# Reordering of the ScalarE and VectorE work in the attention steps, the RG-LRU quads (last one peeled) and the LRU tail

A Trainium2 kernel in raw Bass, reviewed for correctness before it was run.

## The reference

~~~python
import math
import jax, jax.numpy as jnp
from jax import lax
import numpy as np
D_MODEL = 2048
BATCH = 1
SEQ = 256
DEPTH = 2
CHUNK = 64
N_MIXERS = 2
HEAD_DIM = 64
N_HEADS = D_MODEL // HEAD_DIM
N_KV_HEADS = N_HEADS // 8
GROUP = N_HEADS // N_KV_HEADS
WINDOW = 128
WINDOW_CHUNKS = WINDOW // CHUNK
QKV_DIM = (N_HEADS + 2 * N_KV_HEADS) * HEAD_DIM
ROPE_THETA = 10000.0
LRU_WIDTH = D_MODEL
GATE_BLOCKS = 8
GATE_BLOCK_W = LRU_WIDTH // GATE_BLOCKS
CONV_WIDTH = 4
LRU_C = 8.0
D_FF = 4 * D_MODEL
NORM_EPS = 1e-6
NEG_INF = -1e30
kernel_name = "hybrid_swa_sink_rglru_sqrelu_trunk"
def rms_norm(x, g):
    xf = x.astype(jnp.float32)
    y = xf * lax.rsqrt(jnp.mean(xf * xf, axis=-1, keepdims=True) + NORM_EPS)
    return (y * g.astype(jnp.float32)).astype(x.dtype)
def rope(x, pos):
    half = x.shape[-1] // 2
    freqs = ROPE_THETA ** (-jnp.arange(half, dtype=jnp.float32) / half)
    ang = pos[:, None] * freqs[None, :]
    cos = jnp.cos(ang)[None, :, None, :]
    sin = jnp.sin(ang)[None, :, None, :]
    xf = x.astype(jnp.float32)
    x1, x2 = xf[..., :half], xf[..., half:]
    out = jnp.concatenate([x1 * cos - x2 * sin, x2 * cos + x1 * sin], axis=-1)
    return out.astype(x.dtype)
def swa_sink_attention(h, w_qkv, b_qkv, sinks, w_o, b_o):
    B, S, _ = h.shape
    nc = S // CHUNK
    qkv = h @ w_qkv + b_qkv
    q = qkv[..., : N_HEADS * HEAD_DIM].reshape(B, S, N_HEADS, HEAD_DIM)
    k = qkv[..., N_HEADS * HEAD_DIM: (N_HEADS + N_KV_HEADS) * HEAD_DIM].reshape(B, S, N_KV_HEADS, HEAD_DIM)
    v = qkv[..., (N_HEADS + N_KV_HEADS) * HEAD_DIM:].reshape(B, S, N_KV_HEADS, HEAD_DIM)
    pos = jnp.arange(S, dtype=jnp.float32)
    q = rope(q, pos)
    k = rope(k, pos)
    qb = q.reshape(B, nc, CHUNK, N_KV_HEADS, GROUP, HEAD_DIM)
    pad = ((0, 0), (WINDOW_CHUNKS - 1, 0), (0, 0), (0, 0), (0, 0))
    kp = jnp.pad(k.reshape(B, nc, CHUNK, N_KV_HEADS, HEAD_DIM), pad)
    vp = jnp.pad(v.reshape(B, nc, CHUNK, N_KV_HEADS, HEAD_DIM), pad)
    k_band = jnp.concatenate([kp[:, j:j + nc] for j in range(WINDOW_CHUNKS)], axis=2)
    v_band = jnp.concatenate([vp[:, j:j + nc] for j in range(WINDOW_CHUNKS)], axis=2)
    key_chunk = (jnp.arange(nc)[:, None] - (WINDOW_CHUNKS - 1)
                 + (jnp.arange(WINDOW_CHUNKS * CHUNK) // CHUNK)[None, :])
    valid = (key_chunk >= 0)[None, :, None, None, None, :]
    scale = 1.0 / math.sqrt(HEAD_DIM)
    scores = jnp.einsum('bcqkgd,bcskd->bckgqs', qb.astype(jnp.float32),
                        k_band.astype(jnp.float32)) * scale
    scores = jnp.where(valid, scores, NEG_INF)
    sink = sinks.astype(jnp.float32).reshape(N_KV_HEADS, GROUP)[None, None, :, :, None, None]
    sink = jnp.broadcast_to(sink, scores.shape[:-1] + (1,))
    probs = jax.nn.softmax(jnp.concatenate([scores, sink], axis=-1), axis=-1)[..., :-1]
    out = jnp.einsum('bckgqs,bcskd->bcqkgd', probs.astype(v.dtype), v_band)
    out = out.reshape(B, S, N_HEADS * HEAD_DIM)
    return out @ w_o + b_o
def rglru_block(h, w_in, b_in, conv_w, conv_b, gate_a_w, gate_a_b, gate_x_w, gate_x_b, lam, w_out, b_out):
    B, S, _ = h.shape
    proj = h @ w_in + b_in
    y_br = jax.nn.gelu(proj[..., :LRU_WIDTH], approximate=True)
    x_br = proj[..., LRU_WIDTH:]
    xp = jnp.pad(x_br, ((0, 0), (CONV_WIDTH - 1, 0), (0, 0)))
    xc = conv_b
    for tap in range(CONV_WIDTH):
        xc = xc + xp[:, tap:tap + S] * conv_w[tap]
    xh = xc.reshape(B, S, GATE_BLOCKS, GATE_BLOCK_W)
    r = jax.nn.sigmoid((jnp.einsum('bsnd,nde->bsne', xh, gate_a_w).reshape(B, S, LRU_WIDTH)
                        + gate_a_b).astype(jnp.float32))
    i = jax.nn.sigmoid((jnp.einsum('bsnd,nde->bsne', xh, gate_x_w).reshape(B, S, LRU_WIDTH)
                        + gate_x_b).astype(jnp.float32))
    log_a = -LRU_C * r * jax.nn.softplus(-lam.astype(jnp.float32))
    a = jnp.exp(log_a)
    mult = jnp.sqrt(-jnp.expm1(2.0 * log_a))
    u = mult * (i * xc.astype(jnp.float32))
    def step(carry, inp):
        a_t, u_t = inp
        carry = a_t * carry + u_t
        return carry, carry
    h0 = jnp.zeros((B, LRU_WIDTH), jnp.float32)
    _, hs = lax.scan(step, h0, (jnp.swapaxes(a, 0, 1), jnp.swapaxes(u, 0, 1)))
    hs = jnp.swapaxes(hs, 0, 1).astype(h.dtype)
    return (hs * y_br) @ w_out + b_out
def sqrelu_mlp(h, w_up, w_down):
    return jnp.square(jax.nn.relu(h @ w_up)) @ w_down
def setup_inputs(seed: int = 0) -> dict:
    key = jax.random.key(seed)
    ks = iter(jax.random.split(key, 32))
    n_a = (DEPTH + N_MIXERS - 1) // N_MIXERS
    n_b = DEPTH // N_MIXERS
    f32 = jnp.float32
    def nrm(shape, fan_in):
        return jax.random.normal(next(ks), shape, f32) * (fan_in ** -0.5)
    def small(shape, s=0.01):
        return jax.random.normal(next(ks), shape, f32) * s
    x = jax.random.normal(next(ks), (BATCH, SEQ, D_MODEL), f32)
    mix_norm = 1.0 + small((DEPTH, D_MODEL), 0.05)
    mlp_norm = 1.0 + small((DEPTH, D_MODEL), 0.05)
    final_norm = 1.0 + small((D_MODEL,), 0.05)
    a_w_qkv = nrm((n_a, D_MODEL, QKV_DIM), D_MODEL)
    a_b_qkv = small((n_a, QKV_DIM))
    a_sinks = jax.random.normal(next(ks), (n_a, N_HEADS), f32) * 0.5
    a_w_o = nrm((n_a, N_HEADS * HEAD_DIM, D_MODEL), N_HEADS * HEAD_DIM)
    a_b_o = small((n_a, D_MODEL))
    b_w_in = nrm((n_b, D_MODEL, 2 * LRU_WIDTH), D_MODEL)
    b_b_in = small((n_b, 2 * LRU_WIDTH))
    b_conv_w = nrm((n_b, CONV_WIDTH, LRU_WIDTH), CONV_WIDTH)
    b_conv_b = small((n_b, LRU_WIDTH))
    b_gate_a_w = nrm((n_b, GATE_BLOCKS, GATE_BLOCK_W, GATE_BLOCK_W), GATE_BLOCK_W)
    b_gate_a_b = small((n_b, LRU_WIDTH))
    b_gate_x_w = nrm((n_b, GATE_BLOCKS, GATE_BLOCK_W, GATE_BLOCK_W), GATE_BLOCK_W)
    b_gate_x_b = small((n_b, LRU_WIDTH))
    u = jax.random.uniform(next(ks), (n_b, LRU_WIDTH), f32, 0.9, 0.999)
    base = u ** (1.0 / LRU_C)
    b_lambda = jnp.log(base) - jnp.log1p(-base)
    b_w_out = nrm((n_b, LRU_WIDTH, D_MODEL), LRU_WIDTH)
    b_b_out = small((n_b, D_MODEL))
    mlp_w_up = nrm((DEPTH, D_MODEL, D_FF), D_MODEL)
    mlp_w_down = nrm((DEPTH, D_FF, D_MODEL), D_FF)
    return {"x": x, "mix_norm": mix_norm, "mlp_norm": mlp_norm, "final_norm": final_norm,
            "a_w_qkv": a_w_qkv, "a_b_qkv": a_b_qkv, "a_sinks": a_sinks, "a_w_o": a_w_o, "a_b_o": a_b_o,
            "b_w_in": b_w_in, "b_b_in": b_b_in, "b_conv_w": b_conv_w, "b_conv_b": b_conv_b,
            "b_gate_a_w": b_gate_a_w, "b_gate_a_b": b_gate_a_b, "b_gate_x_w": b_gate_x_w,
            "b_gate_x_b": b_gate_x_b, "b_lambda": b_lambda, "b_w_out": b_w_out, "b_b_out": b_b_out,
            "mlp_w_up": mlp_w_up, "mlp_w_down": mlp_w_down}
def reference(x, mix_norm, mlp_norm, final_norm, a_w_qkv, a_b_qkv, a_sinks, a_w_o, a_b_o,
              b_w_in, b_b_in, b_conv_w, b_conv_b, b_gate_a_w, b_gate_a_b, b_gate_x_w, b_gate_x_b,
              b_lambda, b_w_out, b_b_out, mlp_w_up, mlp_w_down):
    h = x
    for layer in range(DEPTH):
        j = layer // N_MIXERS
        hn = rms_norm(h, mix_norm[layer])
        if layer % N_MIXERS == 0:
            mix = swa_sink_attention(hn, a_w_qkv[j], a_b_qkv[j], a_sinks[j], a_w_o[j], a_b_o[j])
        else:
            mix = rglru_block(hn, b_w_in[j], b_b_in[j], b_conv_w[j], b_conv_b[j],
                              b_gate_a_w[j], b_gate_a_b[j], b_gate_x_w[j], b_gate_x_b[j],
                              b_lambda[j], b_w_out[j], b_b_out[j])
        h = h + mix
        h = h + sqrelu_mlp(rms_norm(h, mlp_norm[layer]), mlp_w_up[layer], mlp_w_down[layer])
    return rms_norm(h, final_norm)
_drawn_inputs = setup_inputs
def setup_inputs(seed=0):
    import zlib
    import numpy as np
    out = dict(_drawn_inputs(seed))
    spreads = {}
    factors = {'a_b_qkv': 3.539,
     'a_sinks': 8.0,
     'a_b_o': 3.611,
     'b_b_in': 3.978,
     'b_conv_b': 3.937,
     'b_gate_a_b': 64.0,
     'b_gate_x_b': 29.208,
     'b_b_out': 8.0}
    for name, (base, spread) in spreads.items():
        noise = np.random.default_rng([zlib.crc32(name.encode()), seed]).standard_normal(out[name].shape)
        drawn = base * np.exp(spread * noise) if base else spread * noise
        out[name] = __import__('jax').numpy.asarray(drawn.astype(out[name].dtype))
    for name, factor in factors.items():
        out[name] = (out[name] * factor).astype(out[name].dtype)
    return out
~~~

## The kernel before

This version passed the check below.

Parts that the change does not touch are left out, as marked.

~~~python
from contextlib import ExitStack, contextmanager
import numpy as np
import concourse.bass as bass
from concourse import mybir
F32 = mybir.dt.float32
F32R = mybir.dt.float32r
ALU = mybir.AluOpType
ACT = mybir.ActivationFunctionType
AX_X = mybir.AxisListType.X
PART = 128
TOK = 256
D = 2048
KT = D // PART
HEADS = 32
KV_HEADS = 4
HD = 64
D_FF = 4 * D
GROUPS = D_FF // D
GATE_BLOCKS = 8
TAPS = 4
EPS = 1e-6
NEG_BIG = -1e30 * 8.0
SCALE = HD ** -0.5
CH_KT = 4
PAIR_N = 256
CHUNKS = KT // CH_KT
WARM_UP = 17
SLOTS = 2 * CHUNKS
Q_QKV = (HEADS + 2 * KV_HEADS) * HD // 512
Q_WO = D // 512
Q_MLP = GROUPS * 2 * (D // 512)
Q_IN = 2 * D // 512
QB_QKV = 0
QB_WO = QB_QKV + Q_QKV
QB_MLP0 = QB_WO + Q_WO
QB_IN = QB_MLP0 + Q_MLP
QB_OUT = QB_IN + Q_IN
QB_MLP1 = QB_OUT + Q_WO
QUADS = QB_MLP1 + Q_MLP
PAIRS = D // PAIR_N
MID_ATT = 0
MID_MLP0 = MID_ATT + PAIRS
MID_LRU = MID_MLP0 + GROUPS * PAIRS
MID_MLP1 = MID_LRU + PAIRS
VEC = {}
# ... lines 46 to 51 left out
VEC_N = _at
def late_done(q):
    return q * SLOTS + 7
class Count:
# ... lines 56 to 61 left out
    def value(self):
        return self.fixed if self.moving is None else self.moving + self.fixed
@contextmanager
def repeat(eng, start, stop, count=None, per_turn=0):
    if count is None:
        with eng.Fori(start, stop) as i:
# ... lines 68 to 70 left out
    with eng.Fori(start, stop) as i:
        turn = (i - start) * per_turn if start else i * per_turn
        count.moving = turn if moving is None else moving + turn
        yield i
        assert count.fixed - fixed == per_turn, (count.fixed - fixed, per_turn)
    count.moving = moving
    count.fixed = fixed + (stop - start) * per_turn
def build(nc, x_l, vec_d, const_d, w_qkv, w_o, w_in, ga_w, gx_w, w_out, w_up, w_down, out_l):
# ... lines 79 to 88 left out
    with ctx:
        def sb(name, shape, dt=F32, at=ctx):
            return at.enter_context(nc.sbuf_tensor(name, shape, dt))
        def sem(name):
            return ctx.enter_context(nc.semaphore(name))
# ... lines 94 to 114 left out
        vcur = sb("vcur", [PART, 2, 4, 2 * HD], F32R, att)
        before = ExitStack()
        first_sq = sb("first_sq", [PART, KT, TOK], F32, before)
        before.close()
        vraw = sb("vraw", [PART, KV_HEADS, 4, HD], F32, att)
        qz = sb("qz", [PART, 2, 4, 192], F32R, att)
# ... lines 121 to 151 left out
        ps = ctx.enter_context(nc.psum_tensor("ps", [PART, 4, 512], F32))
        aux = ctx.enter_context(nc.psum_tensor("aux", [PART, 4, 512], F32))
# ... lines 154 to 204 left out
        def _(sp):
# ... lines 206 to 245 left out
            load_lru(0)
            with sp.Fori(1, GATE_BLOCKS) as n:
                load_lru(n)
            with sp.Fori(0, Q_WO) as i:
                load_quad(i + QB_OUT, out_v, 0, i * 512)
            load_mlp(QB_MLP1, 1)
            for j in range(PAIRS):
# ... lines 253 to 269 left out
        def _(act):
            step = Count(act_step)
            def split_hi(q, half_i, s, used=None):
                slot = half_i * CHUNKS + s
# ... lines 274 to 279 left out
            def next_hi(q, half_i, s):
                split_hi(q, 1, s) if half_i == 0 else split_hi(q + 1, 0, s)
            def copy_half(q, half_i, bias=None, done=None):
                act.wait_ge(wts_used, (q * 2 + half_i + 1) * CHUNKS if done is None else done)
                if not (isinstance(q, int) and q == 0 and half_i == 0):
                    act.wait_ge(psum_free, q * 2 + half_i)
# ... lines 286 to 332 left out
            def first_squares(pairs):
                for j in pairs:
                    nc.scalar.activation(first_sq[:, 2 * j:2 * j + 2, :], h_pair(j), ACT.Square
                                         ).then_inc(sq_ready, 1)
            def roped_hi(j):
                act.wait_ge(roped, j + 2)
                if not (isinstance(j, int) and j == 0):
# ... lines 340 to 369 left out
                nc.scalar.activation(v_twice(0), vraw[:, g, :, :].unsqueeze(2).to_broadcast([PART, 4, 2, HD]), ACT.Copy
                                     ).then_inc(vcur_hi, 1)
            for s, squares in enumerate(((0, 1, 2), (3, 4, 5), (6, 7))):
                next_hi(0, 0, s)
                first_squares(squares)
            copy_half(0, 0)
            next_hi(0, 0, 3)
            next_hi(0, 1, 0)
            next_hi(0, 1, 1)
            next_hi(0, 1, 2)
            root(0)
            copy_half(0, 1)
            next_hi(0, 1, 3)
            act.wait_ge(vec_loaded, 16)
            qkv_bias(0, 16, u[:, 0, :], u[:, 1, :], rope_in)
            next_hi(1, 0, 0)
            qkv_bias(1, 18, vt[:, 0, HD:HD + TOK], vt[:, 1, HD:HD + TOK], vt_ready)
            next_hi(1, 0, 1)
            act.wait_ge(zeros_set, 3)
            act.wait_ge(roped, 1)
            act.wait_ge(kswapped, 1)
            for head, side, src in key_places:
                last = nc.scalar.activation(key_out(0, head, side), src, ACT.Copy, scale=head_rows[:, side:side + 1])
            last.then_inc(k_hi, 1)
            next_hi(1, 0, 2)
            copy_half(1, 0)
            q_bias(0)
            next_hi(1, 0, 3)
            roped_hi(0)
            for s in range(3):
                next_hi(1, 1, s)
            copy_half(1, 1)
            next_hi(1, 1, 3)
            q_bias(1)
            nc.scalar.activation(rms[:, 0:1], eps[:, :], ACT.Exp)
            softmax_exp(0, 0)
            softmax_exp(0, 1)
            roped_hi(1)
            def attention_step(q, half_i, j):
                for s in range(3):
                    next_hi(q, half_i, s)
                pt_split_hi(j - 1)
                if half_i == 0:
                    act.wait_ge(v_read, 1)
                    vcur_split_hi(q - 2)
                copy_half(q, half_i)
                next_hi(q, half_i, 3)
                q_bias(j + 1)
                softmax_exp(j, 0)
                softmax_exp(j, 1)
                att_hi(j - 1)
                roped_hi(j + 1)
            attention_step(2, 0, 1)
            attention_step(2, 1, 2)
            with act.Fori(3, Q_QKV) as q:
                attention_step(q, 0, q * 2 - 3)
                attention_step(q, 1, q * 2 - 2)
            last = PAIRS - 1
            vcur_split_hi(KV_HEADS - 1)
            next_hi(QB_WO, 0, 0)
            next_hi(QB_WO, 0, 1)
            softmax_exp(last, 0, late_prob)
            pt_split_hi(last - 1)
            softmax_exp(last, 1, late_prob)
            next_hi(QB_WO, 0, 2)
            late_hi(QB_WO)
            att_hi(last - 1)
            pt_split_hi(last, xs)
            after_late_hi(QB_WO, 0)
            att_hi(last)
            after_late_hi(QB_WO, 1)
            after_late_hi(QB_WO, 2)
            late_residuals(QB_WO, "b_o", (1, "mlp0"))
            def residual_step(q, half_i, j, bias=None, norm=None):
                for s in range(3):
                    next_hi(q, half_i, s)
                residual(q, half_i, j, bias, norm)
                next_hi(q, half_i, 3)
            with act.Fori(1, Q_WO) as i:
                residual_step(i + QB_WO, 0, i * 2, ("b_o", i * 2), (1, "mlp0"))
                residual_step(i + QB_WO, 1, i * 2 + 1, ("b_o", i * 2 + 1), (1, "mlp0"))
            def up_step(q, half_i, j, relus, norm=None):
                for s in range(3):
                    next_hi(q, half_i, s)
                if norm is not None:
                    root(norm)
                copy_half(q, half_i)
                act.wait_ge(relu_ready, relus + 1)
                nc.scalar.activation(mid[:, 0, bass.ds(j * 2, 2), :], u[:, :, :], ACT.Square).then_inc(mid_hi, 1)
                next_hi(q, half_i, 3)
            def mlp(base, norm, gain, relus):
                def up_quad(q, i, r, norm=None):
                    up_step(q, 0, i * 2, r, norm)
                    up_step(q, 1, i * 2 + 1, r + 1)
                up_quad(base, 0, relus, norm)
                with act.Fori(1, 4) as i:
                    up_quad(i + base, i, i * 2 + relus)
                with act.Fori(0, 4) as i:
                    residual_step(i + (base + 4), 0, i * 2)
                    residual_step(i + (base + 4), 1, i * 2 + 1)
                with act.Fori(1, GROUPS - 1) as g:
                    with act.Fori(0, 4) as i:
# ... lines 472 to 491 left out
                    last = nc.scalar.activation(g_i[:, b, :], aux[:, 1, b * TOK:(b + 1) * TOK], ACT.Sigmoid,
                                                bias=col("gx_b", n * 2 + b))
                last.then_inc(sig_done, 1)
            def decay_tanh(n):
                act.wait_ge(sig_done, n + 1)
                for b in range(2):
                    nc.scalar.activation(th[:, b, :], g_r[:, b, :], ACT.Tanh,
                                         scale=lru[:, 1, bass.ds(n * 2 + b, 1)])
            def decay_exp(n):
                for b in range(2):
                    last = nc.scalar.activation(a_exp[:, b, :], g_r[:, b, :], ACT.Exp,
                                                scale=lru[:, 0, bass.ds(n * 2 + b, 1)])
                last.then_inc(decay_in, 1)
            def y_bias_and_square(n):
                act.wait_ge(y_scaled, n + 1)
                if not (isinstance(n, int) and n == 0):
                    act.wait_ge(gelu_ready, n)
                for b in range(2):
                    last = nc.scalar.activation(y[:, b, :], u[:, b, :], ACT.Identity, bias=col("b_in", n * 2 + b))
                last.then_inc(y_ready, 1)
                act.wait_ge(y_ready, n + 1)
                nc.scalar.activation(ys[:, :, :], y[:, :, :], ACT.Square, scale=0.044715 ** 0.5).then_inc(y_sq, 1)
            def y_tanh_step(n):
                act.wait_ge(z_ready, n + 1)
                nc.scalar.activation(ys[:, :, :], ys[:, :, :], ACT.Tanh, scale=0.7978845608028654).then_inc(y_tanh, 1)
            def roots(n):
                act.wait_ge(decay_in, n + 1)
                nc.scalar.activation(root_t[:, :, :], th[:, :, :], ACT.Sqrt).then_inc(root_done, 1)
            def lru_split_hi(n):
                act.wait_ge(lru_out, n + 1)
                nc.scalar.activation(mid[:, 0, bass.ds(n * 2, 2), :], v[:, :, :], ACT.Copy).then_inc(lru_hi, 1)
            def gate_split_hi(n):
                act.wait_ge(gate_loaded, (n + 1) * 32)
                if not (isinstance(n, int) and n == 0):
                    act.wait_ge(gates_done, n)
                nc.scalar.activation(gate_hi[:, :, :], gate_raw[:, :, :], ACT.Copy).then_inc(gate_hi_ready, 1)
            def conv_first_tap(n):
                act.wait_ge(x_scaled, n + 1)
                for b in range(2):
                    last = nc.scalar.activation(xb[:, b, TAPS - 1:], u[:, b, :], ACT.Identity,
                                                bias=col("b_in", n * 2 + (KT + b)))
                last.then_inc(xb_ready, 1)
                act.wait_ge(xb_ready, n + 1)
                for b in range(2):
                    last = nc.scalar.activation(xc[:, b, :], xb[:, b, 0:TOK], ACT.Identity,
                                                bias=col("conv_b", n * 2 + b), scale=col("conv_w", n * 2 + b))
                last.then_inc(tap_ready, 1)
            def xc_split_hi(n):
                act.wait_ge(xc_ready, n + 1)
                nc.scalar.activation(xc_split[:, 0, :, :], xc[:, :, :], ACT.Copy).then_inc(xc_hi, 1)
            def lru_quad(q, n, before, recur):
                next_hi(q, 0, 0)
                if before:
                    y_bias_and_square(n - 1)
                    gate_sigmoids(n - 1)
                    y_tanh_step(n - 1)
                if before:
                    decay_tanh(n - 1)
                if recur:
                    lru_split_hi(n - 2)
                next_hi(q, 0, 1)
                if before:
                    decay_exp(n - 1)
                next_hi(q, 0, 2)
                if isinstance(n, int) and n == 0:
                    root(2)
                copy_half(q, 0)
                next_hi(q, 0, 3)
                conv_first_tap(n)
                next_hi(q, 1, 0)
                if before:
                    roots(n - 1)
                next_hi(q, 1, 1)
                gate_split_hi(n)
                xc_split_hi(n)
                next_hi(q, 1, 2)
                copy_half(q, 1)
                next_hi(q, 1, 3)
            lru_quad(QB_IN, 0, False, False)
            lru_quad(QB_IN + 1, 1, True, False)
            with act.Fori(2, GATE_BLOCKS) as n:
                lru_quad(n + QB_IN, n, True, True)
            q, n = QB_OUT, GATE_BLOCKS - 1
            nc.scalar.activation(lru[:, 11, 0:1], lru[:, 0, 0:1], ACT.Sigmoid)
            gate_sigmoids(n)
            decay_tanh(n)
            y_bias_and_square(n)
            next_hi(q, 0, 0)
            y_tanh_step(n)
            lru_split_hi(n - 1)
            next_hi(q, 0, 1)
            decay_exp(n)
            next_hi(q, 0, 2)
            roots(n)
            late_hi(q)
            after_late_hi(q, 0)
            lru_split_hi(n)
            after_late_hi(q, 1)
            after_late_hi(q, 2)
            late_residuals(q, "b_out", (3, "mlp1"))
            with act.Fori(1, Q_WO) as i:
                residual_step(i + QB_OUT, 0, i * 2, ("b_out", i * 2), (3, "mlp1"))
                residual_step(i + QB_OUT, 1, i * 2 + 1, ("b_out", i * 2 + 1), (3, "mlp1"))
            last = mlp(QB_MLP1, 3, "mlp1", GROUPS * PAIRS)
            def final_step(q, half_i, j, more=True):
                if more:
                    for s in range(3):
                        next_hi(q, half_i, s)
                copy_half(q, half_i)
                act.wait_ge(h_ready, j + 25)
                act.wait_ge(acc_ready, j + 32)
                nc.scalar.activation(sq[:, :, :], h_pair(j), ACT.Square).then_inc(sq_ready, 1)
                act.wait_ge(sq_ready, j + 33)
                for b in range(2):
                    one = h[:, bass.ds(j * 2 + b, 1), :]
                    done = nc.scalar.activation(one, one, ACT.Copy, scale=col("fin", j * 2 + b))
                done.then_inc(hg_ready, 1)
                if more:
                    next_hi(q, half_i, 3)
            with act.Fori(0, 3) as i:
                final_step(i + last, 0, i * 2)
                final_step(i + last, 1, i * 2 + 1)
            final_step(last + 3, 0, 6)
            nc.scalar.activation(rms[:, 0:1], eps[:, :], ACT.Sqrt)
            final_step(last + 3, 1, 7, False)
            root(4)
        @block.vector
        def _(dve):
            step = Count(dve_step)
            def then(ins):
                step.up(ins)
                dve.wait_ge(dve_step, step.value)
            def split_lo(q, half_i, s):
                slot = half_i * CHUNKS + s
                dve.wait_ge(hi_ready, (q * 2 + half_i) * CHUNKS + s + 1)
                nc.vector.tensor_tensor(w_lo[:, s, :, :], w_raw[:, slot, :, :], w_hi[:, s, :, :].bitcast(F32),
                                        ALU.subtract).then_inc(lo_ready, 1)
            def late_lo(q):
                dve.wait_ge(hi_ready, (q + 1) * SLOTS)
                nc.vector.tensor_tensor(late_w[1], w_raw[:, SLOTS - 1, :, :], late_w[0].bitcast(F32), ALU.subtract
                                        ).then_inc(lo_ready, 1)
            def next_lo(q, half_i, s):
                split_lo(q, 1, s) if half_i == 0 else split_lo(q + 1, 0, s)
            def add_halves(q, half_i):
                dve.wait_ge(half_copied, q * 2 + half_i + 1)
# ... lines 637 to 686 left out
            def sum_first_squares(pairs):
                for j in pairs:
# ... lines 689 to 691 left out
                    nc.vector.tensor_tensor(acc[:, :, :], acc[:, :, :], first_sq[:, 2 * j:2 * j + 2, :],
                                            ALU.add).then_inc(acc_ready, 1)
            def qkv_scale(q, half_i, added=False):
                if not added:
                    add_halves(q, half_i)
                nc.vector.tensor_tensor(u[:, :, :], u[:, :, :], bc2(rstd[:, :]), ALU.mult).then_inc(qkv_scaled, 1)
            def rope(n):
# ... lines 699 to 703 left out
                nc.vector.tensor_tensor(qa, qa, qb, ALU.add).then_inc(roped, 1)
            def q_split_lo(j):
                dve.wait_ge(q_hi, j + 1)
                qc = qz[:, :, :, :].rearrange("p h b (c t) -> p h b c t", c=3)
# ... lines 708 to 746 left out
            for s in range(3):
                next_lo(0, 1, s)
            dve.wait_ge(rms_ready, 1)
            then(nc.vector.reciprocal(rstd[:, :], rms[:, :]))
            qkv_scale(0, 0, added=True)
            next_lo(0, 1, 3)
            dve.wait_ge(const_loaded, 16)
            rope(0)
            then(nc.vector.memset(vt[:, :, 0:HD], 0.0))
            qkv_scale(0, 1)
            next_lo(1, 0, 0)
            next_lo(1, 0, 1)
            dve.wait_ge(k_hi, 1)
            for head, side, src in key_places:
                last = nc.vector.scalar_tensor_tensor(key_out(1, head, side), in0=src, scalar=head_rows[:, side:side + 1],
                                                      in1=key_out(0, head, side).bitcast(F32),
                                                      op0=ALU.mult, op1=ALU.subtract)
            last.then_inc(k_ready, 1)
            next_lo(1, 0, 2)
            qkv_scale(1, 0)
            dve.wait_ge(v_transposed, 1)
            for b in range(2):
                last = nc.vector.tensor_copy(vraw[:, 2 * b:2 * b + 2, :, :],
                                             xs[:, b, :].rearrange("p (c k d) -> p k c d", c=4, k=2))
            last.then_inc(v_read, 1)
            rope(1)
            next_lo(1, 0, 3)
            dve.wait_ge(vec_loaded, 16)
            then(nc.vector.tensor_scalar(neg_sinks, vec[:, VEC["sinks"]:VEC["sinks"] + 64], -1.0, None, ALU.mult))
            q_split_lo(0)
            then(nc.vector.memset(acc[:, :, :], 0.0))
            for s in range(3):
                next_lo(1, 1, s)
            qkv_scale(1, 1)
            next_lo(1, 1, 3)
            softmax_max(0)
            rope(2)
            softmax_scale(0)
            q_split_lo(1)
            def attention_step(q, half_i, j):
                for s in range(3):
                    next_lo(q, half_i, s)
                pt_split_lo(j - 1)
                if half_i == 0:
                    vcur_split_lo(q - 2)
                qkv_scale(q, half_i)
                next_lo(q, half_i, 3)
                softmax_max(j)
                rope(j + 2)
                softmax_scale(j)
                att_lo(j - 1)
                q_split_lo(j + 1)
            attention_step(2, 0, 1)
            attention_step(2, 1, 2)
            with repeat(dve, 3, Q_QKV, step, 10) as q:
                attention_step(q, 0, q * 2 - 3)
                attention_step(q, 1, q * 2 - 2)
            last = PAIRS - 1
            vcur_split_lo(KV_HEADS - 1)
            next_lo(QB_WO, 0, 0)
            next_lo(QB_WO, 0, 1)
            softmax_max(last)
            pt_split_lo(last - 1)
            softmax_scale(last, late_prob)
            next_lo(QB_WO, 0, 2)
            att_lo(last - 1)
            pt_split_lo(last, xs)
            late_lo(QB_WO)
            next_lo(QB_WO, 1, 0)
            att_lo(last)
            next_lo(QB_WO, 1, 1)
            next_lo(QB_WO, 1, 2)
            dve.wait_ge(x_again, 16)
            late_residuals(QB_WO, (1, "mlp0"))
            dve.wait_ge(x_again_rest, 16)
            with dve.Fori(1, Q_WO) as i:
                residual_step(i + QB_WO, 0, i * 2, (1, "mlp0"))
                residual_step(i + QB_WO, 1, i * 2 + 1, (1, "mlp0"))
            def up_step(q, half_i, j, relus, norm=None):
                for s in range(3):
                    next_lo(q, half_i, s)
                if norm is not None:
                    inverse_root(norm)
                add_halves(q, half_i)
                nc.vector.scalar_tensor_tensor(u[:, :, :], in0=u[:, :, :], scalar=0.0, in1=bc2(rstd[:, :]),
                                               op0=ALU.max, op1=ALU.mult).then_inc(relu_ready, 1)
                dve.wait_ge(relu_ready, relus + 1)
                nc.vector.tensor_tensor(v[:, :, :], u[:, :, :], u[:, :, :], ALU.mult).then_inc(squared, 1)
                dve.wait_ge(squared, relus + 1)
                dve.wait_ge(mid_hi, relus + 1)
                nc.vector.tensor_tensor(mid[:, 1, bass.ds(j * 2, 2), :], v[:, :, :],
                                        mid[:, 0, bass.ds(j * 2, 2), :].bitcast(F32), ALU.subtract
                                        ).then_inc(mid_ready, 1)
                next_lo(q, half_i, 3)
            def mlp(base, norm, gain, relus):
                def up_quad(q, i, r, norm=None):
                    up_step(q, 0, i * 2, r, norm)
                    up_step(q, 1, i * 2 + 1, r + 1)
                up_quad(base, 0, relus, norm)
                with dve.Fori(1, 4) as i:
                    up_quad(i + base, i, i * 2 + relus)
                with dve.Fori(0, 4) as i:
# ... lines 849 to 886 left out
            def gate_input(n):
                dve.wait_ge(sig_done, n + 1)
                then(nc.vector.tensor_tensor(driven[:, :, :], g_i[:, :, :], xc[:, :, :], ALU.mult))
            def decay_terms(n):
                dve.wait_ge(decay_in, n + 1)
                then(nc.vector.scalar_tensor_tensor(decay[:, :, :], in0=a_exp[:, :, :], scalar=1.0,
                                                    in1=th[:, :, :], op0=ALU.add, op1=ALU.mult))
                then(nc.vector.tensor_scalar(decay[:, :, :], decay[:, :, :], -1.0, 1.0, ALU.mult, ALU.add))
            def recurrence(n):
                dve.wait_ge(root_done, n + 1)
                then(nc.vector.scalar_tensor_tensor(a_exp[:, :, :], in0=a_exp[:, :, :], scalar=1.0,
                                                    in1=root_t[:, :, :], op0=ALU.add, op1=ALU.mult))
                then(nc.vector.tensor_tensor(driven[:, :, :], driven[:, :, :], a_exp[:, :, :], ALU.mult))
                for b in range(2):
                    ins = nc.vector.tensor_tensor_scan(v[:, b, :], decay[:, b, :], driven[:, b, :], 0.0,
                                                       ALU.mult, ALU.add)
                ins.then_inc(scanned, 1)
            def recurrent_output(n):
                dve.wait_ge(scanned, n + 1)
                nc.vector.scalar_tensor_tensor(v[:, :, :], in0=v[:, :, :], scalar=0.5, in1=gelu[:, :, :],
                                               op0=ALU.mult, op1=ALU.mult).then_inc(lru_out, 1)
            def gelu_argument(n):
                dve.wait_ge(y_sq, n + 1)
                nc.vector.scalar_tensor_tensor(ys[:, :, :], in0=ys[:, :, :], scalar=1.0, in1=y[:, :, :],
                                               op0=ALU.add, op1=ALU.mult).then_inc(z_ready, 1)
            def gelu_product(n, outs):
                dve.wait_ge(y_tanh, n + 1)
                if outs is not None:
                    dve.wait_ge(lru_out, outs)
                nc.vector.scalar_tensor_tensor(gelu[:, :, :], in0=ys[:, :, :], scalar=1.0, in1=y[:, :, :],
                                               op0=ALU.add, op1=ALU.mult).then_inc(gelu_ready, 1)
            def lru_split_lo(n):
                dve.wait_ge(lru_hi, n + 1)
                nc.vector.tensor_tensor(mid[:, 1, bass.ds(n * 2, 2), :], v[:, :, :],
                                        mid[:, 0, bass.ds(n * 2, 2), :].bitcast(F32), ALU.subtract
                                        ).then_inc(mid_ready, 1)
            def gate_split_lo(n):
                dve.wait_ge(gate_hi_ready, n + 1)
                nc.vector.tensor_tensor(gate_lo[:, :, :], gate_raw[:, :, :], gate_hi[:, :, :].bitcast(F32),
                                        ALU.subtract).then_inc(gate_ready, 1)
            def scaled(q, half_i):
                add_halves(q, half_i)
                return nc.vector.tensor_tensor(u[:, :, :], u[:, :, :], bc2(rstd[:, :]), ALU.mult)
            def conv(n):
                dve.wait_ge(tap_ready, n + 1)
                for tap in range(1, TAPS):
                    for b in range(2):
                        last = nc.vector.scalar_tensor_tensor(
                            xc[:, b, :], in0=xb[:, b, tap:tap + TOK], scalar=col("conv_w", n * 2 + (b + tap * KT)),
                            in1=xc[:, b, :], op0=ALU.mult, op1=ALU.add)
                    if tap < TAPS - 1:
                        then(last)
                last.then_inc(xc_ready, 1)
            def xc_split_lo(n):
                dve.wait_ge(xc_hi, n + 1)
                nc.vector.tensor_tensor(xc_split[:, 1, :, :], xc[:, :, :], xc_split[:, 0, :, :].bitcast(F32),
                                        ALU.subtract).then_inc(xc_lo, 1)
            def lru_quad(q, n, before, recur):
                next_lo(q, 0, 0)
                if before:
                    gelu_argument(n - 1)
                if recur:
                    recurrence(n - 2)
                    recurrent_output(n - 2)
                if before:
                    gate_input(n - 1)
                if before:
                    gelu_product(n - 1, n - 1 if recur else None)
                next_lo(q, 0, 1)
                if recur:
                    lru_split_lo(n - 2)
                if before:
                    decay_terms(n - 1)
                next_lo(q, 0, 2)
                if isinstance(n, int) and n == 0:
                    inverse_root(2)
                scaled(q, 0).then_inc(x_scaled, 1)
                next_lo(q, 0, 3)
                conv(n)
                next_lo(q, 1, 0)
                next_lo(q, 1, 1)
                gate_split_lo(n)
                xc_split_lo(n)
                next_lo(q, 1, 2)
                scaled(q, 1).then_inc(y_scaled, 1)
                next_lo(q, 1, 3)
            lru_quad(QB_IN, 0, False, False)
            lru_quad(QB_IN + 1, 1, True, False)
            with repeat(dve, 2, GATE_BLOCKS, step, 7) as n:
                lru_quad(n + QB_IN, n, True, True)
            q, n = QB_OUT, GATE_BLOCKS - 1
            recurrence(n - 1)
            recurrent_output(n - 1)
            gate_input(n)
            gelu_argument(n)
            next_lo(q, 0, 0)
            gelu_product(n, n)
            lru_split_lo(n - 1)
            next_lo(q, 0, 1)
            decay_terms(n)
            next_lo(q, 0, 2)
            recurrence(n)
            recurrent_output(n)
            lru_split_lo(n)
            late_lo(q)
            for s in range(3):
                next_lo(q, 1, s)
            late_residuals(q, (3, "mlp1"))
            with dve.Fori(1, Q_WO) as i:
                residual_step(i + QB_OUT, 0, i * 2, (3, "mlp1"))
                residual_step(i + QB_OUT, 1, i * 2 + 1, (3, "mlp1"))
            last = mlp(QB_MLP1, 3, "mlp1", GROUPS * PAIRS)
            def final_step(q, half_i, j, more=True):
                if more:
                    for s in range(3):
                        next_lo(q, half_i, s)
                add_halves(q, half_i)
                nc.vector.tensor_tensor(h_pair(j), h_pair(j), u[:, :, :], ALU.add).then_inc(h_ready, 1)
                if more:
                    dve.wait_ge(sq_ready, j + 33)
                    sum_squares().then_inc(acc_ready, 1)
                    next_lo(q, half_i, 3)
            with dve.Fori(0, 3) as i:
                final_step(i + last, 0, i * 2)
                final_step(i + last, 1, i * 2 + 1)
            final_step(last + 3, 0, 6)
            final_step(last + 3, 1, 7, False)
            dve.wait_ge(rms_ready, 5)
            then(nc.vector.reciprocal(rstd[:, :], rms[:, :]))
            dve.wait_ge(hg_ready, PAIRS)
            for j in range(PAIRS):
                nc.vector.tensor_tensor(h_pair(j), h_pair(j), bc2(rstd[:, :]), ALU.mult).then_inc(final_ready, 1)
        @block.tensor
        def _(pe):
            def products(q, half_i, s, operand, ready_sem, ready, late=False):
                pe.wait_ge(lo_ready, (q * 2 + half_i) * CHUNKS + s + 1)
                if s == 0 and not (isinstance(q, int) and q == 0):
                    pe.wait_ge(psum_free, q * 2 + half_i - 1)
                pe.wait_ge(ready_sem, ready + 2 * s + 2)
                hi, lo = late_w if late else (w_hi[:, s], w_lo[:, s])
                for k in range(CH_KT):
                    kt = s * CH_KT + k
                    for b in range(2):
                        nc.tensor.matmul(ps[:, 2 * half_i + b, :], hi[:, k, b * PART:(b + 1) * PART],
                                         operand[:, :, kt, :], start=kt == 0, stop=False)
                    for b in range(2):
                        last = nc.tensor.matmul(ps[:, 2 * half_i + b, TOK:2 * TOK], lo[:, k, b * PART:(b + 1) * PART],
                                                operand[:, 0, kt, :], start=False, stop=kt == KT - 1)
                last.then_inc(wts_used, 1)
            def pair(q, half_i, operand, ready_sem, ready, between=None):
                for s in range(CHUNKS):
                    products(q, half_i, s, operand, ready_sem, ready)
                    if between and s in between:
# ... lines 1040 to 1043 left out
            def three(out, hi_w, lo_w, hi_x, lo_x, first, last):
                nc.tensor.matmul(out, hi_w, hi_x, start=first, stop=False)
                nc.tensor.matmul(out, hi_w, lo_x, start=False, stop=False)
                return nc.tensor.matmul(out, lo_w, hi_x, start=False, stop=last)
            def stats(n):
                pe.wait_ge(acc_ready, 8 * (n + 1))
                nc.tensor.matmul(x3[:, 0:TOK], ones[:, :], acc[:, 0, :], start=True, stop=False)
                nc.tensor.matmul(x3[:, 0:TOK], ones[:, :], acc[:, 1, :], start=False, stop=True
                                 ).then_inc(stats_done, 1)
            def swap_keys():
                pe.wait_ge(roped, 1)
                nc.tensor.matmul(x3, swap, qa, start=True, stop=True).then_inc(kswapped, 1)
            def transpose_v():
                pe.wait_ge(vt_ready, 1)
# ... lines 1058 to 1062 left out
            def scores(j, g):
                pe.wait_ge(q_ready, j + 1)
                if isinstance(j, int) and j == 0:
                    pe.wait_ge(v_read, 1)
                    pe.wait_ge(k_ready, 1)
                else:
                    pe.wait_ge(exp_done, j * 2)
                for b in range(2):
# ... lines 1071 to 1090 left out
            def attend(j, g):
# ... lines 1092 to 1096 left out
                for c in range(4):
                    last = three(att_out[:, c], vcur[:, 0, c, :], vcur[:, 1, c, :], p_hi[:, c], p_lo[:, c], True, True)
                last.then_inc(att_done, 1)
            qkv = (xn, xn_ready, 0)
            pe.wait_ge(consts_set, 2)
            with pe.Fori(0, WARM_UP):
                nc.tensor.matmul(x0[:, 0:PART], ones[:, :], ones[:, :], start=True, stop=True)
            pair(0, 0, *qkv)
            pair(0, 1, *qkv, {2: lambda: stats(0)})
# ... lines 1106 to 1165 left out
            quad(QB_IN, *lru_in, {3: lambda: stats(2)})
            with pe.Fori(1, GATE_BLOCKS) as n:
                quad(n + QB_IN, *lru_in, {0: lambda: gates(n - 1)})
            lru_done = (mid, mid_ready, MID_LRU)
            gates(GATE_BLOCKS - 1)
            late_quad(QB_OUT, lru_done, {})
            with pe.Fori(1, Q_WO) as i:
                quad(i + QB_OUT, *lru_done)
            mlp(QB_MLP1, 3, MID_MLP1)
            pe.wait_ge(acc_ready, 5 * PAIRS - 1)
            for b in range(2):
                nc.tensor.matmul(x3[:, 0:TOK], ones[:, :], acc[:, b, :], start=b == 0, stop=False)
            pe.wait_ge(sq_ready, 5 * PAIRS)
            for b in range(2):
                last = nc.tensor.matmul(x3[:, 0:TOK], ones[:, :], sq[:, b, :], start=False, stop=b == 1)
            last.then_inc(stats_done, 1)
def _rope_tables():
# ... lines 1183 to 1199 left out
def kernel(**inputs):
# ... lines 1201 to 1212 left out
    for name in ("a_w_qkv", "a_w_o", "b_w_in", "b_gate_a_w", "b_gate_x_w", "b_w_out", "mlp_w_up", "mlp_w_down"):
        arrays[name] = np.ascontiguousarray(a[name])
    nc = bacc.Bacc("TRN2", target_bir_lowering=False, num_devices=1)
    arrays = {f"{n}_dram": v for n, v in arrays.items()}
    args = [nc.dram_tensor(n, v.shape, mybir.dt.from_np(v.dtype), kind="ExternalInput").ap()
            for n, v in arrays.items()]
    out = nc.dram_tensor("out_l", (PART, KT, TOK), F32, kind="ExternalOutput").ap()
# ... lines 1220 to 1224 left out
~~~

## The change

The change shortens dependency chains between ScalarE, VectorE and TensorE. In attention, the next query pair is split before the previous attention output, so that the scores can start sooner. In the LRU quads, the weight split for the next quad goes ahead of the convolution. The last quad is peeled so that its gate operands are ready early, and the tail brings the gelu and decay chain of the last block forward while the split of block 6 moves out of the way of the last recurrence.

~~~diff
--- before.py
+++ after.py
@@ -416,10 +416,10 @@
                 next_hi(q, half_i, 3)
                 q_bias(j + 1)
                 softmax_exp(j, 0)
                 softmax_exp(j, 1)
+                roped_hi(j + 1)
                 att_hi(j - 1)
-                roped_hi(j + 1)
             attention_step(2, 0, 1)
             attention_step(2, 1, 2)
             with act.Fori(3, Q_QKV) as q:
                 attention_step(q, 0, q * 2 - 3)
@@ -538,9 +538,9 @@
                 last.then_inc(tap_ready, 1)
             def xc_split_hi(n):
                 act.wait_ge(xc_ready, n + 1)
                 nc.scalar.activation(xc_split[:, 0, :, :], xc[:, :, :], ACT.Copy).then_inc(xc_hi, 1)
-            def lru_quad(q, n, before, recur):
+            def lru_quad(q, n, before, recur, last=False):
                 next_hi(q, 0, 0)
                 if before:
                     y_bias_and_square(n - 1)
                     gate_sigmoids(n - 1)
@@ -556,34 +556,43 @@
                 if isinstance(n, int) and n == 0:
                     root(2)
                 copy_half(q, 0)
                 next_hi(q, 0, 3)
-                conv_first_tap(n)
-                next_hi(q, 1, 0)
-                if before:
+                if last:
+                    gate_split_hi(n)
+                    conv_first_tap(n)
+                    next_hi(q, 1, 0)
                     roots(n - 1)
-                next_hi(q, 1, 1)
-                gate_split_hi(n)
-                xc_split_hi(n)
+                    xc_split_hi(n)
+                    next_hi(q, 1, 1)
+                else:
+                    next_hi(q, 1, 0)
+                    conv_first_tap(n)
+                    if before:
+                        roots(n - 1)
+                    next_hi(q, 1, 1)
+                    gate_split_hi(n)
+                    xc_split_hi(n)
                 next_hi(q, 1, 2)
                 copy_half(q, 1)
                 next_hi(q, 1, 3)
             lru_quad(QB_IN, 0, False, False)
             lru_quad(QB_IN + 1, 1, True, False)
-            with act.Fori(2, GATE_BLOCKS) as n:
+            with act.Fori(2, GATE_BLOCKS - 1) as n:
                 lru_quad(n + QB_IN, n, True, True)
+            lru_quad(QB_OUT - 1, GATE_BLOCKS - 1, True, True, True)
             q, n = QB_OUT, GATE_BLOCKS - 1
             nc.scalar.activation(lru[:, 11, 0:1], lru[:, 0, 0:1], ACT.Sigmoid)
             gate_sigmoids(n)
+            y_bias_and_square(n)
             decay_tanh(n)
-            y_bias_and_square(n)
+            y_tanh_step(n)
             next_hi(q, 0, 0)
-            y_tanh_step(n)
-            lru_split_hi(n - 1)
+            decay_exp(n)
             next_hi(q, 0, 1)
-            decay_exp(n)
             next_hi(q, 0, 2)
             roots(n)
+            lru_split_hi(n - 1)
             late_hi(q)
             after_late_hi(q, 0)
             lru_split_hi(n)
             after_late_hi(q, 1)
@@ -793,10 +802,10 @@
                 next_lo(q, half_i, 3)
                 softmax_max(j)
                 rope(j + 2)
                 softmax_scale(j)
+                q_split_lo(j + 1)
                 att_lo(j - 1)
-                q_split_lo(j + 1)
             attention_step(2, 0, 1)
             attention_step(2, 1, 2)
             with repeat(dve, 3, Q_QKV, step, 10) as q:
                 attention_step(q, 0, q * 2 - 3)
@@ -940,9 +949,9 @@
             def xc_split_lo(n):
                 dve.wait_ge(xc_hi, n + 1)
                 nc.vector.tensor_tensor(xc_split[:, 1, :, :], xc[:, :, :], xc_split[:, 0, :, :].bitcast(F32),
                                         ALU.subtract).then_inc(xc_lo, 1)
-            def lru_quad(q, n, before, recur):
+            def lru_quad(q, n, before, recur, last=False):
                 next_lo(q, 0, 0)
                 if before:
                     gelu_argument(n - 1)
                 if recur:
@@ -961,32 +970,40 @@
                 if isinstance(n, int) and n == 0:
                     inverse_root(2)
                 scaled(q, 0).then_inc(x_scaled, 1)
                 next_lo(q, 0, 3)
-                conv(n)
-                next_lo(q, 1, 0)
-                next_lo(q, 1, 1)
-                gate_split_lo(n)
-                xc_split_lo(n)
+                if last:
+                    gate_split_lo(n)
+                    conv(n)
+                    next_lo(q, 1, 0)
+                    xc_split_lo(n)
+                    next_lo(q, 1, 1)
+                else:
+                    next_lo(q, 1, 0)
+                    conv(n)
+                    next_lo(q, 1, 1)
+                    gate_split_lo(n)
+                    xc_split_lo(n)
                 next_lo(q, 1, 2)
                 scaled(q, 1).then_inc(y_scaled, 1)
                 next_lo(q, 1, 3)
             lru_quad(QB_IN, 0, False, False)
             lru_quad(QB_IN + 1, 1, True, False)
-            with repeat(dve, 2, GATE_BLOCKS, step, 7) as n:
+            with repeat(dve, 2, GATE_BLOCKS - 1, step, 7) as n:
                 lru_quad(n + QB_IN, n, True, True)
+            lru_quad(QB_OUT - 1, GATE_BLOCKS - 1, True, True, True)
             q, n = QB_OUT, GATE_BLOCKS - 1
             recurrence(n - 1)
             recurrent_output(n - 1)
             gate_input(n)
             gelu_argument(n)
+            gelu_product(n, n)
             next_lo(q, 0, 0)
-            gelu_product(n, n)
-            lru_split_lo(n - 1)
+            decay_terms(n)
             next_lo(q, 0, 1)
-            decay_terms(n)
             next_lo(q, 0, 2)
             recurrence(n)
+            lru_split_lo(n - 1)
             recurrent_output(n)
             lru_split_lo(n)
             late_lo(q)
             for s in range(3):
~~~

## The check

The check is the build for the chip, then a run in the instruction-level simulator with its race detector on. The run must end, and the outputs must be finite and agree with the reference within bounds. The ways it can end:

A. it passes
B. a data race: two accesses to the same memory (SBUF, PSUM or DRAM) that nothing orders, a PSUM bank conflict among them
C. a semaphore race: a wait that different increments can meet, or an increment or clear that is not ordered with a wait and can change what the wait sees
D. deadlock or hang: instructions wait on each other for ever, whether the build finds the cycle, the simulator stops, or the run times out
E. NaN or inf turns up in an output or on the way
F. wrong values: finite, but they differ from the reference by more than the check allows
G. a read of memory that was never written or still holds another tile's data, or an access out of bounds
H. the build refuses the kernel: no space, an operand or instruction that the hardware rules do not allow, or a check of the builder such as low-precision accumulation
I. the chip stops the program with an error

## The review, before the run

**Attention steps.** ScalarE now runs `roped_hi(j + 1)` before `att_hi(j - 1)`, and VectorE runs `q_split_lo(j + 1)` before `att_lo(j - 1)`, so the two engines still agree on order. `roped_hi(j+1)` needs `roped >= j+3`, which comes from `rope(j + 2)`, earlier in the same VectorE step. `q_ready` no longer implies that `att_lo(j-1)` is done. `attend(j)` should still be ordered by its probability operand, because `pt_split_lo(j)` follows `att_lo(j-1)` on VectorE. The waits inside `attend` and the bank map are not shown, so a small doubt remains. The ten `then` steps per trip are unchanged.

**LRU loop, trips 0 to 6.** `next_hi(q, 1, 0)` now precedes `conv_first_tap(n)`. It depends on `products(q,1,0)`, whose low part comes from `next_lo(q,0,0)`, so there is no cycle. `u` is rewritten by `scaled(q, 1)` only after `conv(n)`, which waited for `tap_ready`. `xc` is rewritten after `x_scaled`, which follows `gate_input(n-1)`.

**Peeled quad.** `QB_OUT - 1` equals `QB_IN + 7`, which is right for n = 7. `repeat(dve, 2, GATE_BLOCKS - 1, step, 7)` counts 2 + 1 + 2 + 2 = 7 steps per trip, and the peeled call continues from a fixed count. `gate_split_hi(7)` still waits for `gates_done >= 7`. The order of `hi_ready` and `lo_ready` increments is unchanged.

**Tail, waits.** There is no deadlock. Chunk 2 of `QB_OUT` needs `mid_ready` at MID_LRU + 6, and blocks 0 to 5 are already split, so `next_hi(q, 0, 2)` can proceed before block 6 is split. `decay_exp(7)` overwrites `a_exp` after `y_tanh_step(7)` waited for `z_ready >= 8`. That increment follows `recurrence(6)` on VectorE, so `a_exp` and `root_t` are safe. `gelu_product(7, 7)` waits for `lru_out >= 7`, so `gelu` is safe.

**Tail, buffer `v`: the least trustworthy place.** There is one `v`, with no index on the block. `recurrence(n)` writes all of it through `tensor_tensor_scan(v[:, b, :], ...)`, and `recurrent_output(n)` scales it in place. `lru_split_hi(n)` and `lru_split_lo(n)` then read it into `mid`. Block 6 must therefore be read by both splits before the scan of block 7.

The old VectorE tail ran `lru_split_lo(n - 1)` before `recurrence(n)`. That call waits for `lru_hi >= 7`, so it also ordered ScalarE's read before the scan. The new VectorE order is:
- `recurrent_output(6)` raises `lru_out` to 7.
- `recurrence(7)` waits only for `root_done >= 8`, then scans into `v`.
- `lru_split_lo(6)` waits for `lru_hi >= 7`, then reads `v`.

On ScalarE, `roots(7)` raises `root_done` to 8, and only afterwards does `lru_split_hi(6)` read `v`. Its wait, `act.wait_ge(lru_out, n + 1)`, is `lru_out >= 7` and is already satisfied. No semaphore connects this ScalarE read with the scan that VectorE may now start. The two small operations on `a_exp` and `driven` ahead of the scan give time but no ordering.

`lru_split_lo(6)` also reads `v` directly behind the scan that wrote it, without waiting for `scanned`. The Trainium skill's VectorE page says that the drain between operations does not make a same-engine read after write safe.

The values are wrong too. The low half of block 6 becomes scan(7) − hi(6), so hi + lo in `mid` is roughly the ungated scan of block 7. This feeds `w_out` and everything after it. With the race detector on, the unordered accesses to `v` should be reported before the output comparison.

**Numerics and build.** There is no new arithmetic, shape or allocation. Integer block indices were already used for n = 0 and 1.

Chances: A 3%, B 86%, C 1%, D 2%, E 1%, F 6%, G 0.5%, H 0.5%, I 0%.
Forecast: B

## The result

The version failed with a data race.

~~~text
RaceCondition: Single-core race (core 0)
WRITE(v) without proper synchronization with prior op READ(v) which is Activation instruction #907, but this WRITE is only synchronized with Activation instructions through #906.
Prior Instruction I-2603 : ACT Activation wait:S[lru_out]>=7 out=[dt.float32r@mid_set+3072:[[8192, 128], [1, 512]]] in=[dt.float32@v_set:[[512, 128], [1, 512]], 0, 1, 0] func=ActivationFunctionType.Copy  update:S[lru_hi]++1
Current Instruction I-5406 : DVE TensorScalarPtr wait:S[dve_step]>=123 out=[dt.float32@v_set:[[512, 128], [1, 256]]] in=[dt.float32@decay_set:[[512, 128], [1, 256]], 0, dt.float32@driven_set:[[512, 128], [1, 256]]] op0=AluOpType.mult reverse0=False op1=AluOpType.add reverse1=False apply_transpose=False is_tensor_scalar_addr=False is_scalar_tensor_tensor=True is_tensor_tensor_scan=True negate_second_output=False 
~~~

## The repair

A later version passed the same check. Against the failing version:

~~~diff
--- before.py
+++ after.py
@@ -580,24 +580,24 @@
             with act.Fori(2, GATE_BLOCKS - 1) as n:
                 lru_quad(n + QB_IN, n, True, True)
             lru_quad(QB_OUT - 1, GATE_BLOCKS - 1, True, True, True)
             q, n = QB_OUT, GATE_BLOCKS - 1
             nc.scalar.activation(lru[:, 11, 0:1], lru[:, 0, 0:1], ACT.Sigmoid)
             gate_sigmoids(n)
             y_bias_and_square(n)
             decay_tanh(n)
             y_tanh_step(n)
+            lru_split_hi(n - 1)
             next_hi(q, 0, 0)
             decay_exp(n)
             next_hi(q, 0, 1)
             next_hi(q, 0, 2)
             roots(n)
-            lru_split_hi(n - 1)
             late_hi(q)
             after_late_hi(q, 0)
             lru_split_hi(n)
             after_late_hi(q, 1)
             after_late_hi(q, 2)
             late_residuals(q, "b_out", (3, "mlp1"))
             with act.Fori(1, Q_WO) as i:
                 residual_step(i + QB_OUT, 0, i * 2, ("b_out", i * 2), (3, "mlp1"))
                 residual_step(i + QB_OUT, 1, i * 2 + 1, ("b_out", i * 2 + 1), (3, "mlp1"))
@@ -991,24 +991,24 @@
             with repeat(dve, 2, GATE_BLOCKS - 1, step, 7) as n:
                 lru_quad(n + QB_IN, n, True, True)
             lru_quad(QB_OUT - 1, GATE_BLOCKS - 1, True, True, True)
             q, n = QB_OUT, GATE_BLOCKS - 1
             recurrence(n - 1)
             recurrent_output(n - 1)
             gate_input(n)
             gelu_argument(n)
             gelu_product(n, n)
+            lru_split_lo(n - 1)
             next_lo(q, 0, 0)
             decay_terms(n)
             next_lo(q, 0, 1)
             next_lo(q, 0, 2)
             recurrence(n)
-            lru_split_lo(n - 1)
             recurrent_output(n)
             lru_split_lo(n)
             late_lo(q)
             for s in range(3):
                 next_lo(q, 1, s)
             late_residuals(q, (3, "mlp1"))
             with dve.Fori(1, Q_WO) as i:
                 residual_step(i + QB_OUT, 0, i * 2, (3, "mlp1"))
                 residual_step(i + QB_OUT, 1, i * 2 + 1, (3, "mlp1"))
~~~

## Which parts matter

Each of these was run through the same check:

- only the part of the repair at lines 594 to 594 (from `lru_split_hi(n - 1)`) of the failing version: deadlocked ("DeadlockException: Deadlock detected! / simulate(): machine quiescent with 50 timeline(s) still parked — deadlock: /   core 0 I-10186: parked on SemWait { wait: SyncWait { sync_type: semaphore, id: 96, ant_name: Some("barrier_Pool_Activation_PE_DVE_SP_gather"), wait_mode: sem_ge_imm, wait_value: Some(4), wait_reg: None }, receive_overhead_ns: 8 }")
- only the part of the repair at lines 1000 to 1000 (from `next_lo(q, 0, 0)`) of the failing version: failed with a data race ("RaceCondition: Single-core race (core 0) / READ(v) without proper synchronization with prior op WRITE(v) which is DVE instruction #1043, but this READ is only synchronized with DVE instructions through #1042. / Prior Instruction I-5408 : DVE TensorScalarPtr wait:S[dve_step]>=123 out=[dt.float32@v_set:[[512, 128], [1, 256]]] in=[dt.float32@decay_set:[[512, 128], [1, 256]], 0, dt.float32@driven_set:[[512, 128], [1, 256]]] op0=AluOpType.mult reverse0=False op1=AluOpType.add reverse1=False apply_transpose=False is_tensor_scalar_addr=False is_scalar_tensor_te")
- the repair without its part at lines 589 to 589 (from `next_hi(q, 0, 0)`) of the failing version: deadlocked ("DeadlockException: Deadlock detected! / simulate(): machine quiescent with 11 timeline(s) still parked — deadlock: /   core 0 I-10186: parked on SemWait { wait: SyncWait { sync_type: semaphore, id: 96, ant_name: Some("barrier_Pool_Activation_PE_DVE_SP_gather"), wait_mode: sem_ge_imm, wait_value: Some(4), wait_reg: None }, receive_overhead_ns: 8 }")
- the repair without its part at lines 594 to 594 (from `lru_split_hi(n - 1)`) of the failing version: failed with a data race ("RaceCondition: Single-core race (core 0) / WRITE(mid) without proper synchronization with prior op READ(mid) which is DVE instruction #1035, but this WRITE is only synchronized with DVE instructions through #1033. / Prior Instruction I-5393 : DVE TensorTensor wait:S[lru_hi]>=7 out=[dt.float32r@mid_set+7168:[[8192, 128], [1, 512]]] in=[dt.float32@v_set:[[512, 128], [1, 512]], dt.float32@mid_set+3072:[[8192, 128], [1, 512]]] op=AluOpType.subtract  update:S[mid_ready]++1")
- the repair without its part at lines 1000 to 1000 (from `next_lo(q, 0, 0)`) of the failing version: deadlocked ("DeadlockException: Deadlock detected! / simulate(): machine quiescent with 48 timeline(s) still parked — deadlock: /   core 0 I-10186: parked on SemWait { wait: SyncWait { sync_type: semaphore, id: 96, ant_name: Some("barrier_Pool_Activation_PE_DVE_SP_gather"), wait_mode: sem_ge_imm, wait_value: Some(4), wait_reg: None }, receive_overhead_ns: 8 }")
- the repair without its part at lines 1005 to 1005 (from `lru_split_lo(n - 1)`) of the failing version: failed with a data race ("RaceCondition: Single-core race (core 0) / READ(v) without proper synchronization with prior op WRITE(v) which is DVE instruction #1043, but this READ is only synchronized with DVE instructions through #1042. / Prior Instruction I-5408 : DVE TensorScalarPtr wait:S[dve_step]>=123 out=[dt.float32@v_set:[[512, 128], [1, 256]]] in=[dt.float32@decay_set:[[512, 128], [1, 256]], 0, dt.float32@driven_set:[[512, 128], [1, 256]]] op0=AluOpType.mult reverse0=False op1=AluOpType.add reverse1=False apply_transpose=False is_tensor_scalar_addr=False is_scalar_tensor_te")

## Why

**The fault.** There is one `v` for all LRU blocks. `recurrence(n)` fills it with `tensor_tensor_scan(v[:, b, :], ...)`, `recurrent_output(n)` gates it in place, and `lru_split_hi(n)` and `lru_split_lo(n)` read it into `mid`. The change moved both splits of block 6 (`n - 1` with n = 7) to a place that does not come before the next scan. On VectorE the tail became `recurrence(n)`, then `lru_split_lo(n - 1)`. On ScalarE it became `roots(n)`, then `lru_split_hi(n - 1)`.

**How the message comes about.** The prior instruction waits `S[lru_out]>=7`, raises `lru_hi` and writes at `mid_set+3072`. Since 12 × 256 = 3072, this is `lru_split_hi(6)`. The current instruction is a scan into the first half of `v`. Only `recurrence(7)` scans after block 6 is ready to be split, so it is that one.

`recurrence(7)` waits for `root_done`, which `roots(7)` raises immediately before `lru_split_hi(6)` in ScalarE order. This fits "through #906" against a read at #907. Nothing between that wait and the scan waits for `lru_hi`. The scan may therefore overwrite `v` while ScalarE still reads block 6. Before the change, `lru_split_lo(n - 1)` stood ahead of `recurrence(n)`, and its wait for `lru_hi` >= 7 ordered ScalarE's read before the scan, while its own read stood ahead of the scan in VectorE order.

**A second fault behind the first.** The late `lru_split_lo(6)` reads `v` after the scan of block 7 without waiting for `scanned`. The repair without its part at 1005, which keeps this late call, fails on a read of `v` behind that scan; the reader is not printed, but by the code it is this call, which does not wait for `scanned`. Even with a wait it would compute scan(7) − hi(6), so the place itself is wrong.

**The repair, part by part.**
- Line 1000 puts `lru_split_lo(n - 1)` before `recurrence(n)` and restores the wait on `lru_hi`. Applied alone, the reported race is gone and the run stops later, at the leftover late `lru_split_lo`. By itself this line removes the ScalarE race; by the code the ScalarE move orders that read too, because `roots(7)`, whose `root_done` the scan waits for, then follows it.
- Line 1005 removes the late `lru_split_lo`. Without it the read of `v` after the scan still races, so it removes the second fault.
- Lines 589 and 594 move `lru_split_hi(n - 1)` together.
  - If only 594 is applied, `lru_split_hi(6)` is gone. ScalarE's next split is `lru_split_hi(7)`, which needs `lru_out` >= 8. VectorE's `lru_split_lo(6)`, ahead of `recurrent_output(7)`, needs `lru_hi` >= 7, which only a ScalarE split can raise. Each therefore waits for the other.
  - The repair without 589 also deadlocks: `lru_split_hi(6)` is gone there too, and `lru_split_lo(6)`, standing earlier, waits for `lru_hi` >= 7 ahead of `next_lo(q, 0, 0)`.
  - Without 594 the call runs twice. The second one rewrites `mid` at 3072 with no order against the VectorE split that reads it.
- The repair without 1000 has no `lru_split_lo(6)`. `mid_ready` then comes up one short of the MID_LRU + 8 that `products` needs for s = 3, and the run deadlocks.

The repair is a real cure: both reads of block 6 now finish before the scan of block 7. By the code, 1000 and 1005 together, with `lru_split_hi` left late, would order both reads of block 6 before the scan, and the ScalarE move adds a second order through `root_done` and lets VectorE's wait be met sooner. That combination was not run.

**Not involved.** The repair leaves the attention reordering, the new order inside `lru_quad`, the peeled last quad and the earlier `decay_exp`, `y_tanh_step` and `gelu_product` as they were, and the version passes.

**Not settled.** The size of the value error is not shown, because the race was reported first. The deadlock messages name only a barrier wait, so the parked pairs above come from the code. The bodies of `late_hi` and `late_quad` are left out.

## On a chip

By the code it would do harm: `lru_split_lo(6)` follows the scan of block 7 in VectorE's own order, so the low half of block 6 would be formed largely from block 7's data and the output would be wrong without an error. ScalarE's read of `v` would race the scan as well, and the Trainium skill's page on VectorE says the drain between operations does not make a same-engine read after write safe. No run on a chip is shown.

## The review in hindsight

The review was right on the letter and the place. The deciding step was to treat `v` as one buffer with no block index and to ask what orders its readers with the next writer. It saw that the old `lru_split_lo(n - 1)` also ordered ScalarE's read through `lru_hi`, and that the new `recurrence(7)` waits on ScalarE only through `root_done`, raised just before that read.

It also named the second fault, the read of `v` behind the scan without `scanned`, and the run of the repair without 1005 confirms it. Its remark on wrong values follows from the code, but no failing run reached the output comparison. The doubt it left over `attend` was settled by the repaired version, which keeps that order and passes.

## What to carry to other kernels

When a consumer is moved past the next write of a buffer that all blocks share, list every reader of the old contents on every engine and find the wait that orders each with the new writer. A consumer's wait may also order another engine's read, as the wait on `lru_hi` did here, so moving that consumer can remove both orders. A read on the same engine behind the write needs a wait or an explicit drain between them too, and when a call that raises a semaphore is moved, exactly one copy must remain: the partial repairs deadlocked with none and raced with two.
